# A change to a kernel

A Trainium2 kernel in raw Bass for eight cores. Each change is traced through the code before it is run; then its result is given, and at the end why.

## The inputs

From the reference program:

~~~python
D_MODEL = 1024
BATCH = 2
SEQ = 8192
DEPTH = 1
HEAD_DIM = 128
ATT_HEADS = 4
DILATED_PAIRS = ((128, 1), (512, 4), (2048, 16))
N_DIL_GROUPS = len(DILATED_PAIRS)
Q_W = N_DIL_GROUPS * ATT_HEADS * HEAD_DIM
KV_W = ATT_HEADS * HEAD_DIM
POOL_WINDOWS = (2, 4, 8, 16)
N_POOL_GROUPS = len(POOL_WINDOWS)
POOL_GROUP_DIM = 128
POOL_W = N_POOL_GROUPS * POOL_GROUP_DIM
MIX_W = KV_W + POOL_W
IN_W = Q_W + 2 * KV_W + POOL_W
BLOCK = 128
ROT_DIM = HEAD_DIM // 4
ROT_HALF = ROT_DIM // 2
ROPE_THETA = 500000.0
N_MEM = 256
X_HEADS = 4
X_W = X_HEADS * HEAD_DIM
D_FF = ((8 * D_MODEL // 3 + 255) // 256) * 256
EPS = 1e-6
NEG_INF = -1e30
kernel_name = "hybrid_pool_dilated_attn_block"
def setup_inputs(seed: int = 0) -> dict:
    key = jax.random.key(seed)
    ks = jax.random.split(key, 24)
    f32 = jnp.float32
    def w(k, shape, fan_in):
        return jax.random.normal(k, shape, f32) * (fan_in ** -0.5)
    def gain(k, shape):
        return 1.0 + 0.02 * jax.random.normal(k, shape, f32)
    x = jax.random.normal(ks[0], (BATCH, SEQ, D_MODEL), f32)
    mem = jax.random.normal(ks[1], (BATCH, N_MEM, D_MODEL), f32)
    offset = jax.random.randint(ks[2], (BATCH, 1), 0, 4096, dtype=jnp.int32)
    positions = jnp.arange(SEQ, dtype=jnp.int32)[None, :] + offset
    return {
        "x": x,
        "mem": mem,
        "positions": positions,
        "mix_norm_g": gain(ks[3], (DEPTH, D_MODEL)),
        "w_in": w(ks[4], (DEPTH, D_MODEL, IN_W), D_MODEL),
        "q_norm_g": gain(ks[5], (DEPTH, HEAD_DIM)),
        "k_norm_g": gain(ks[6], (DEPTH, HEAD_DIM)),
        "pool_w": w(ks[7], (DEPTH, N_POOL_GROUPS, POOL_GROUP_DIM, POOL_GROUP_DIM), POOL_GROUP_DIM),
        "pool_scale": gain(ks[8], (DEPTH, POOL_W)),
        "w_out": w(ks[9], (DEPTH, MIX_W, D_MODEL), MIX_W),
        "cross_norm_g": gain(ks[10], (DEPTH, D_MODEL)),
        "mem_norm_g": gain(ks[11], (DEPTH, D_MODEL)),
        "w_cq": w(ks[12], (DEPTH, D_MODEL, X_W), D_MODEL),
        "w_ckv": w(ks[13], (DEPTH, D_MODEL, 2 * X_W), D_MODEL),
        "cq_norm_g": gain(ks[14], (DEPTH, HEAD_DIM)),
        "ck_norm_g": gain(ks[15], (DEPTH, HEAD_DIM)),
        "w_co": w(ks[16], (DEPTH, X_W, D_MODEL), X_W),
        "ffn_norm_g": gain(ks[17], (DEPTH, D_MODEL)),
        "w_gate_up": w(ks[18], (DEPTH, D_MODEL, 2 * D_FF), D_MODEL),
        "w_down": w(ks[19], (DEPTH, D_FF, D_MODEL), D_FF),
    }
~~~

## The kernel

This version passes the check below. Parts that the changes do not touch are left out, as marked.

~~~python
import contextlib
import numpy as np
import concourse.bass as bass
import concourse.mybir as mybir
from concourse.bass_utils import run_bass_kernel_spmd
F32 = mybir.dt.float32
BF16 = mybir.dt.bfloat16
I32 = mybir.dt.int32
AF = mybir.ActivationFunctionType
ALU = mybir.AluOpType
EPOCH = 12000
NDMASEM = {"sp": 20, "pool": 6, "act": 4, "pe": 1, "dve": 1}
N_CORES = 8
TOK = 2048
HALO = 2048
D = 1024
DFF = 2816
PI = float(np.pi)
class Op:
    __slots__ = ("eng", "emit", "deps", "needs_inc", "is_dma", "sem", "val", "prev_val")
# ... lines 21 to 23 left out
        self.deps = []
# ... lines 25 to 29 left out
class Prog:
    ENGS = ("pe", "act", "dve", "pool", "sp")
    def __init__(self, nc):
        self.nc = nc
        self.streams = {e: [] for e in self.ENGS}
        self.last_w = {}
        self.readers = {}
    def _add(self, eng, emit, reads, writes, is_dma):
        o = Op(eng, emit, is_dma)
# ... lines 39 to 45 stand in the diff
                deps[id(w)] = w
        for k in writes:
            w = self.last_w.get(k)
            if w is not None:
                deps[id(w)] = w
            for rd in self.readers.get(k, ()):
                deps[id(rd)] = rd
        for r in reads:
            lst = self.readers.setdefault(r, [])
# ... lines 55 to 70 left out
    def op(self, eng, emit, reads=(), writes=()):
        return self._add(eng, emit, reads, writes, False)
# ... lines 73 to 76 left out
    def barrier(self):
        lasts = []
        for e in self.ENGS:
            st = self.streams[e]
# ... lines 81 to 99 left out
    def sync_on(self, src_engs, dst_engs):
        lasts = []
        for e in src_engs:
            st = self.streams[e]
# ... lines 104 to 122 left out
    def finalize_and_emit(self, final_wait_ops):
# ... lines 124 to 129 left out
        with contextlib.ExitStack() as es:
# ... lines 131 to 137 left out
            for e in self.ENGS:
# ... lines 139 to 141 left out
                for o in self.streams[e]:
                    if o.is_dma:
                        si = nd % NDMASEM[e]
                        nd += 1
                        o.sem = dma_sems[e][si]
# ... lines 147 to 154 left out
            def run_stream(e, eh):
                known = {}
                nw = 0
                for o in self.streams[e]:
                    waits = {}
                    for d in o.deps:
                        key = id(d.sem)
# ... lines 162 to 165 left out
                    if o.is_dma and o.prev_val > 0:
                        key = id(o.sem)
# ... lines 168 to 170 left out
                    for key, (s, v) in waits.items():
# ... lines 172 to 181 left out
                if e == "sp":
                    for o in final_wait_ops:
                        if known.get(id(o.sem), 0) < o.val:
                            eh.wait_ge(o.sem, o.val)
                            known[id(o.sem)] = o.val
# ... lines 187 to 205 left out
KB = 1024
C_CROSS, C_MEM, C_FFN, C_CQ, C_CK, C_MIX = 0, 8, 16, 24, 25, 26
C_CQS, C_EPS = 34, 35
NCOL = 36
SC = float(128.0 ** -0.5)
EPSV = 1e-6
DBG = {}
def build_program():
# ... lines 214 to 220 left out
    cols_d = dt("cols", [128, NCOL], F32)
    gain_d = dt("gains", [128, 256], F32)
    cb_d = dt("cb", [128, 128], F32)
    bm_d = dt("bm", [128, 1152], F32)
    mask_d = dt("masks", [128, 256 + 1024 + 4096], F32)
    w_in_d = dt("w_in_t", [6, 2, 128, 2048], F32)
    w_out_d = dt("w_out_t", [128, 8192], F32)
# ... lines 228 to 232 left out
    pw_d = dt("pool_w_t", [128, 512], F32)
    psc_d = dt("pool_s_b", [128, 512], F32)
    outT = dt("outT", [D, TOK], F32, "ExternalOutput")
    v_dram = dt("v_scr", [4, 2 * TOK, 128], BF16, "Internal")
    es = contextlib.ExitStack()
    with es:
        arena = es.enter_context(nc.sbuf_tensor("arena", [128, ARENA_BYTES // 4], F32))
        psall = es.enter_context(nc.psum_tensor("psall", [128, 8 * 512], F32))
        psb = [psall[:, i * 512:(i + 1) * 512] for i in range(8)]
        P = Prog(nc)
        def view(off, nelem, dtp):
            off = int(round(off * KB)) if isinstance(off, float) else off
            sz = 2 if dtp == BF16 else 4
            assert off % 32 == 0, off
            nb = nelem * sz
            assert nb % 4 == 0 and off + nb <= ARENA_BYTES, (off, nb)
            v = arena[:, off // 4:(off + nb) // 4]
            if dtp != F32:
                v = v.bitcast(dtp)
            return v
        def ap2(v, p0, npart, col0, dims):
            pstride = v.ap[0][0]
            return bass.AP(v.tensor, v.offset + p0 * pstride + col0, [[pstride, npart]] + [list(d) for d in dims])
        def MM(out, lhsT, rhs, start, stop, r, w):
            P.op("pe", lambda e: e.matmul(out, lhsT=lhsT, rhs=rhs, start=start, stop=stop), r, w)
        def TR(out, in_, r, w):
            P.op("pe", lambda e: e.transpose(out=out, in_=in_, identity=ident), r, w)
        def ACT(out, in_, func, r, w, bias=None, scale=None, acc=None):
            kw = {}
            if bias is not None:
                kw["bias"] = bias
            if scale is not None:
                kw["scale"] = scale
            if acc is not None:
                kw["accum_out"] = acc
            P.op("act", lambda e: e.activation(out=out, in_=in_, func=func, **kw), r, w)
        def TT(eng, out, in0, in1, op, r, w):
            P.op(eng, lambda e: e.tensor_tensor(out=out, in0=in0, in1=in1, op=op), r, w)
        def TS(eng, out, in0, s1, s2, op0, op1, r, w):
            if op1 is None:
                P.op(eng, lambda e: e.tensor_scalar(out=out, in0=in0, scalar1=s1, scalar2=None, op0=op0), r, w)
            else:
                P.op(eng, lambda e: e.tensor_scalar(out=out, in0=in0, scalar1=s1, scalar2=s2, op0=op0, op1=op1), r, w)
# ... lines 276 to 281 stand in the diff
            else:
                P.op(eng, lambda e: e.tensor_copy(out=out, in_=in_), r, w)
        def MEMSET(eng, out, val, w):
            P.op(eng, lambda e: e.memset(out, val), (), w)
        def DMA(q, out, in_, r, w, **kw):
            return P.dma(q, lambda e: e.dma_start(out=out, in_=in_, **kw), r, w)
        def WLOAD(out, in_, w, r=()):
            return P.dma("pool", lambda e: e.dma_start(out=out, in_=in_, max_dma_last_dim=4096), r, w)
        cols = view(0, NCOL, F32)
        ident = view(256, 128, BF16)
        ones = view(512, 128, BF16)
        Bedge = view(768, 128, BF16)
        gk = view(1 * KB, 128, F32)
        gq = view(1 * KB + 512, 128, F32)
        Bm = view(2 * KB, 1024, BF16)
        cosT = view(4 * KB, 512, F32)
        SS = view(6 * KB, 1024, F32)
        poolw = view(10 * KB, 512, BF16)
        stat = view(11 * KB, 256, F32)
        pooled = view(12 * KB, 4 * 2048, BF16)
# ... lines 302 to 304 left out
        wch = [view(108 * KB + c * 8 * KB, 4096, BF16) for c in range(6)]
        xb = [view(156 * KB + i * 8 * KB, 4096, BF16) for i in range(3)]
        Z = 181 * KB + 256
        qs = [view(Z + i * 2 * KB, 1024, BF16) for i in range(3)]
        rt1 = [view(Z + 6 * KB + i * 2 * KB, 256, F32) for i in range(2)]
        rt2 = [view(Z + 7 * KB + i * 2 * KB, 256, F32) for i in range(2)]
# ... lines 311 to 321 stand in the diff
        CONSTS = ["cols"]
        def xs(T, kc):
            b = T // 4
            return xb[(b + 2) % 3][:, (T % 4) * 1024 + kc * 128:(T % 4) * 1024 + kc * 128 + 128]
        def load_w(c, hf):
            n = 2 * load_w.order.index(c) + hf
            i = n % 4
            DMA("sp", wst[i], w_in_d[c, hf], [], [("ws", i)])
            return i
        load_w.order = [0, 1, 3, 4, 5, 2]
        def scale_w(c, hf, engs):
            i = (2 * load_w.order.index(c) + hf) % 4
            for k in range(4):
                kc = hf * 4 + k
                out = wch[c][:, kc * 512:(kc + 1) * 512]
                in_ = wst[i][:, k * 512:(k + 1) * 512]
                e = engs[k % len(engs)]
                if e == "act":
                    ACT(out, in_, AF.Copy, [("ws", i), "cols"], [("w", c, kc)], scale=col(C_MIX + kc))
                else:
                    TS(e, out, in_, col(C_MIX + kc), None, ALU.mult, None, [("ws", i), "cols"], [("w", c, kc)])
        def load_x(T0, n, r=()):
            b = T0 // 4
# ... lines 345 to 361 stand in the diff
        psc = view(22 * KB, 512, F32)
# ... lines 363 to 376 stand in the diff
        ang2 = view(19 * KB, 512, F32)
        CP("dve", posf, posi, ["posi"], ["posf"])
        TT("dve", ap2(ang, 0, 128, 0, [[16, 32], [1, 16]]), ap2(posf, 0, 128, 0, [[1, 32], [0, 16]]),
           ap2(invf, 0, 128, 0, [[0, 32], [1, 16]]), ALU.mult, ["posf", "invf"], ["ang"])
        C1 = 6.28125
        C2 = float(2 * np.pi - 6.28125)
        TS("dve", kf, ang, float(1.0 / (2 * np.pi)), None, ALU.mult, None, ["ang"], ["kf"])
        CP("dve", ki, kf, ["kf"], ["ki"])
        CP("dve", kf, ki, ["ki"], ["kf"])
        STT(ang, kf, -C1, ang, ALU.mult, ALU.add, ["kf", "ang"], ["ang"])
        STT(ang, kf, -C2, ang, ALU.mult, ALU.add, ["kf", "ang"], ["ang"])
        TS("dve", kf, ang, PI, -2 * PI, ALU.is_gt, ALU.mult, ["ang"], ["kf"])
        TT("dve", ang, ang, kf, ALU.add, ["ang", "kf"], ["ang"])
        TS("dve", kf, ang, -PI, 2 * PI, ALU.is_lt, ALU.mult, ["ang"], ["kf"])
        TT("dve", ang, ang, kf, ALU.add, ["ang", "kf"], ["ang"])
        ss3 = [[32, 32], [1, 16]]
        a3 = ap2(ang, 0, 128, 0, [[16, 32], [1, 16]])
        ACT(ap2(SS, 0, 128, 16, ss3), a3, AF.Sin, ["ang"], ["SS1"])
        ACT(ap2(SS, 0, 128, 0, ss3), a3, AF.Sin, ["ang"], ["SS0"], scale=-1.0)
        TS("dve", ang2, ang, PI / 2, None, ALU.add, None, ["ang"], ["ang2"])
# ... lines 397 to 406 stand in the diff
        bankc = {"n": 0}
        pend = {}
        def at(slot, f):
            pend.setdefault(slot, []).append(f)
        def run_slot(slot):
            for f in pend.pop(slot, ()):
                f()
        NB = 5
        def unit(T, c):
            bk = bankc["n"] % NB
            bankc["n"] += 1
            for kc in range(8):
                MM(psb[bk], xs(T, kc), wch[c][:, kc * 512:(kc + 1) * 512], kc == 0, kc == 7,
                   [("x", T), ("w", c, kc)], [("ps", bk)])
            return bk
        def gunit(T):
# ... lines 423 to 456 stand in the diff
                d3 = [[128, nh], [16, 2], [1, 16]]
                src = ap2(q_, 0, 128, 0, d3)
                swp = ap2(q_, 0, 128, 16, [[128, nh], [-16, 2], [1, 16]])
# ... lines 460 to 478 stand in the diff
                        CP("dve", o, i_, [("ps", b)], [("KT", h, T) for h in range(4)])
                    else:
                        jt = T - 16
                        o = ap2(QT[0][g], 0, 128, 8 * jt, [[10 * KB, 4], [128, 16], [1, 8]])
# ... lines 483 to 496 stand in the diff
                ACT(vst[i], psb[bk], AF.Copy, [("ps", bk), ("rr", T % 4)], [("vst", i)], scale=st(RR, T % 4))
                DMA("sp", v_dram[:, T * 128:(T + 1) * 128, :].rearrange("h t d -> t h d"),
                    vst[i].rearrange("p (h d) -> p h d", h=4), [("vst", i)], [("vd", T)])
            at(slot + 1, f)
        def u_post(slot, T, bk):
            i = T % 3
            def f():
                ACT(ust[i], psb[bk], AF.Copy, [("ps", bk), ("rr", T % 4)], [("ust", i)], scale=st(RR, T % 4))
            at(slot + 1, f)
            if T < 16:
                return
            def conv():
                first = T == 16
                ip = (T - 1) % 3
                for g in range(4):
# ... lines 512 to 545 stand in the diff
                bk = unit(T, 1)
# ... lines 547 to 590 stand in the diff
        wkeys = lambda cs: [("w", c, kc) for c in cs for kc in range(8)]
        vb_old = [[("x", T) for T in range(20, 28)], wkeys([2, 3, 4])]
        v16 = [view(VB[i], 4096, BF16) for i in range(2)]
        v4 = [view(VB[i] + 8 * KB, 2560, BF16) for i in range(2)]
        v1 = [view(VB[i] + 13 * KB, 17 * 128, BF16) for i in range(2)]
        attnT = view(108 * KB, 4 * 2048, BF16)
        mk1 = [mk1_0] + [view(142 * KB + i * 2 * KB, 1024, BF16) for i in range(3)]
# ... lines 598 to 608 stand in the diff
                allv, [("v16", i)] + old)
            DMA("sp", v4[i].rearrange("p (a c) -> p a c", a=5), vd[1536:4096].rearrange("(a p r) d -> p a (r d)", a=5, r=4),
                allv, [("v4", i)] + old)
            DMA("sp", v1[i].rearrange("p (a c) -> p a c", a=17), vd[1920:4096].rearrange("(a p) d -> p a d", a=17),
# ... lines 613 to 622 stand in the diff
            out = []
            kt = KT[h]
            vi = h % 2
            if g == 2:
                for m in range(4):
                    r = r4 + 4 * m
# ... lines 629 to 632 left out
            elif g == 1:
# ... lines 634 to 641 left out
            else:
                for k in [1, 3, 5, 7, 9, 11, 13, 15, 2, 4, 6, 8, 10, 12, 14, 0, 16]:
# ... lines 644 to 654 left out
                    out.append((pc, 4 * n, kt[:, c0:c0 + 128],
                                ap2(QT[h][0], 0, 128, r4 * 128 + i0, [[512, 4], [1, n]]),
                                v1[vi][:, k * 128:(k + 1) * 128], (i0, [[128, 4], [1, n]])))
            return out
        def S_stage(u):
            h, r4, g = units[u]
            sb = 2 * (u % 2)
            rk = [("KT", h, T) for T in range(32)] + [("QT", h, g, j) for j in range(16)]
            for (pc, n, kst, qmv, _, _) in s_items(h, r4, g):
                b = sb + pc // 512
# ... lines 665 to 671 stand in the diff
            elif g == 1:
                o, mk, mkey = Pt[pi], mk4, "mk4"
            else:
                o, mk, mkey = Pt[pi], mk1[r4], ("mk1", r4)
            TT("dve", o, o, mk, ALU.mult, [("pt", pi), mkey], [("pt", pi)])
        def PV_stage(u):
            h, r4, g = units[u]
            c = u // 3
            nb_, db_ = 4 + c % 2, 6 + c % 2
            pi = u % 4
            vi = h % 2
            pt = Pt[pi]
# ... lines 684 to 689 left out
            if g == 2:
                dens = [(ap2(pt, 0, 128, hf * 128, [[256, 4], [1, 128]]), 0, [[1, 512]]) for hf in range(2)]
            elif g == 1:
                dens = [(pt[:, 512:1024], 0, [[64, 2], [128, 4], [1, 64]]), (pt[:, 0:256], 32, [[128, 4], [1, 64]]),
                        (pt[:, 256:512], 0, [[96, 2], [128, 4], [1, 32]])]
            else:
                dens = [(pt[:, 0:512], 0, [[16, 8], [128, 4], [1, 16]]), (pt[:, 512:960], 8, [[16, 7], [128, 4], [1, 16]]),
                        (pt[:, 960:1024], 0, [[120, 2], [128, 4], [1, 8]])]
            for n_, (mv, oc, od) in enumerate(dens):
                MM(ap2(psb[db_], 0, 128, oc, od), ones, mv, first and n_ == 0, g == 0 and n_ == len(dens) - 1,
                   ["ones", ("pt", pi)], [("ps", db_)])
        def fin(c):
# ... lines 702 to 713 stand in the diff
            old = {0: [0], 1: [0, 1], 2: [1, 2], 3: [2, 3]}[tb]
            DMA("sp", hT[:, tb * 4096:(tb + 1) * 4096], xr_d[tb], (),
                [("hT", oc, tb) for oc in range(8)] + [k for s in old for k in slabkeys(s)])
# ... lines 717 to 726 stand in the diff
                if v % 3 == 2:
                    fin(v // 3)
                h, r4, g = units[v]
                if v == 1:
                    late_loads()
                if r4 == 3 and g == 0:
# ... lines 733 to 735 left out
        while pend:
            run_slot(min(pend))
# ... lines 738 to 743 left out
                def f(kc=kc):
                    ACT(rsq[kc % 4], src_kc(kc), AF.Square, srckeys, [("rsq", kc % 4)])
# ... lines 746 to 763 left out
        memn = view(Z + 16 * KB, 8 * 256, BF16)
        hn = view(124 * KB, 8 * TOK, BF16)
# ... lines 766 to 768 left out
        DMA("sp", memf, mem_d, (), ["memf"])
        WLOAD(wckv[:, 0:4096], w_ckv_d[:, 0:4096], [("wckv", 0)])
        WLOAD(wckv[:, 4096:8192], w_ckv_d[:, 4096:8192], [("wckv", 1)])
        WLOAD(wcq, w_cq_d, ["wcq"])
        WLOAD(wco, w_co_d, ["wco"])
        def hv(oc, tb):
# ... lines 775 to 782 stand in the diff
        def mem_rms_steps():
            th = []
            for kc in range(8):
                def f(kc=kc):
                    ACT(rsq[kc % 4][:, 0:256], memf[:, kc * 256:(kc + 1) * 256], AF.Square, ["memf"], [("rsq", kc % 4)])
                    MM(psb[7][:, 0:256], ones, rsq[kc % 4][:, 0:256], kc == 0, kc == 7, [("rsq", kc % 4), "ones"], [("ps", 7)])
                th.append(f)
            def g_():
                ACT(rsd[:, 0:256], psb[7][:, 0:256], AF.Ln, [("ps", 7), "eps"], ["rsd"], bias=col(C_EPS), scale=1.0 / D)
                ACT(rsd[:, 0:256], rsd[:, 0:256], AF.Exp, ["rsd"], ["rsd"], scale=-0.5)
# ... lines 793 to 799 left out
        n_ = 0
        hn3_pend = []
        for tb in range(5):
# ... lines 803 to 810 left out
            for oc in range(8):
                bank = n_ % 4
                n_ += 1
                for kc in range(8):
                    src, skeys = mix_src(kc, tb)
# ... lines 816 to 826 left out
        sqb = [view(Z + i * KB, 512, BF16) for i in range(2)]
# ... lines 828 to 890 left out
        def c_PV(k):
# ... lines 892 to 900 left out
            if mt == 1:
                rd = rdn[u_ % 2]
# ... lines 903 to 931 left out
        def issue_load(k):
# ... lines 933 to 936 left out
            else:
                old = [("qcT", h, t) for h in range(4) for t in range(4)] if wi == 0 else \
# ... lines 939 to 952 left out
        n_ = 0
        for tb in range(4):
# ... lines 955 to 1017 left out
        P.finalize_and_emit(final_ops)
        DBG["stats"] = P.stats
    return nc
def _tile_w(w, ncols_group):
    K, N = w.shape
    kc = K // 128
# ... lines 1024 to 1046 stand in the diff
    def ok(qrel):
        d = qrel[None, :] - k
        return ((d >= 0) & (d <= 128)).astype(f32)
    i = np.arange(128)
    m16 = np.concatenate([ok(i + 128) * halo, ok(i)], axis=1)
    m4 = np.zeros((128, 1024), f32)
    mm = np.arange(4)[:, None]
    place = {1: 512, 3: 768, 2: 0, 0: 256, 4: 384}
    for kt in range(5):
        n = np.arange(64) if 1 <= kt <= 3 else (np.arange(32) + 32 if kt == 0 else np.arange(32))
        q = (4 * n[None, :] + mm).reshape(-1)
        m4[:, place[kt]:place[kt] + q.size] = ok(q) * (halo if kt == 0 else f32(1.0))
    m1 = np.zeros((128, 4096), f32)
    for r4 in range(4):
# ... lines 1061 to 1072 left out
    return bm, np.concatenate([m16, m4, m1], axis=1)
_NC_CACHE = {}
def kernel(x, mem, positions, mix_norm_g, w_in, q_norm_g, k_norm_g, pool_w, pool_scale, w_out,
# ... lines 1076 to 1083 left out
    order = [(1536, 2048), (2048, 2560), (2560, 3072), (0, 512), (512, 1024), (1024, 1536)]
# ... lines 1085 to 1093 left out
        np.concatenate([gate_t.reshape(11, 128, 8, 256), up_t.reshape(11, 128, 8, 256)], axis=3).reshape(11, 128, 4096))
# ... lines 1095 to 1097 left out
    cols = np.zeros((128, NCOL), f32)
# ... lines 1099 to 1107 left out
    gains = np.concatenate([np.repeat(np.asarray(k_norm_g, f32).reshape(1, 128), 128, axis=0),
# ... lines 1109 to 1111 left out
    eye = np.eye(128, dtype=f32)
    tabs = {True: _tables(True), False: _tables(False)}
    in_maps = []
    for c in range(N_CORES):
        b = c // cpb
        s0 = (c % cpb) * TOK
        xa = np.zeros((HALO + TOK, D), f32)
        pp = np.zeros((HALO + TOK,), np.int32)
        if s0 > 0:
            xa[:HALO] = x[b, s0 - HALO:s0, :]
            pp[:HALO] = positions[b, s0 - HALO:s0]
# ... lines 1123 to 1129 stand in the diff
            "xt": xt, "xr": xr, "pos": np.ascontiguousarray(pp.reshape(32, 128).T), "invf": invf, "memt": memt, "cols": cols,
            "gains": gains, "cb": eye, "bm": bm, "masks": masks,
            "w_in_t": w_in_t, "w_out_t": w_out_t, "w_cq_t": w_cq_t, "w_ckv_t": w_ckv_t, "w_co_t": w_co_t,
            "w_gu_t": w_gu_t, "w_d_t": w_d_t, "pool_w_t": pool_w_t, "pool_s_b": pool_s_b,
        })
    if "nc" not in _NC_CACHE:
        _NC_CACHE["nc"] = build_program()
    nc = _NC_CACHE["nc"]
    res = run_bass_kernel_spmd(nc, in_maps, core_ids=list(range(N_CORES)))
    DBG["res"] = res
    out = np.empty((B, S, D), f32)
# ... lines 1141 to 1145 stand in the diff
~~~

## The check

Each version is built for the chip and then run in the instruction-level simulator with its race detector on. The run must end, and the outputs must be finite and agree with the reference within bounds. A version can fail by a data race, a semaphore race, a deadlock, NaN or inf, wrong values, a read of memory that it has not written, or a refusal by the build. The simulator fills memory that was never written with NaN and refuses most reads of bytes that still belong to an earlier tile.

## Change 1, to the kernel above

~~~diff
--- before.py
+++ after.py
@@ -39,7 +39,15 @@
         psr = [r for r in reads if isinstance(r, tuple) and r and r[0] in ("ps", "pss")]
         if psr:
             writes = list(writes) + psr
+        after = [k[1] for k in writes if isinstance(k, tuple) and k[0] == "~"]
+        writes = [k for k in writes if not (isinstance(k, tuple) and k[0] == "~")]
         deps = {}
+        for k in after:
+            w = self.last_w.get(k)
+            if w is not None:
+                deps[id(w)] = w
+            for rd in self.readers.get(k, ()):
+                deps[id(rd)] = rd
         for r in reads:
             w = self.last_w.get(r)
             if w is not None:
@@ -276,6 +284,10 @@
         def STT(out, in0, scalar, in1, op0, op1, r, w, acc=None):
             kw = {} if acc is None else {"accum_out": acc}
             P.op("dve", lambda e: e.scalar_tensor_tensor(out=out, in0=in0, scalar=scalar, in1=in1, op0=op0, op1=op1, **kw), r, w)
+        def RED(out, in_, r, w):
+            P.op("dve", lambda e: e.tensor_reduce(out=out, in_=in_, axis=mybir.AxisListType.X, op=ALU.add), r, w)
+        def RECIP(out, in_, r, w):
+            P.op("dve", lambda e: e.reciprocal(out=out, in_=in_), r, w)
         def CP(eng, out, in_, r, w):
             if eng == "act":
                 ACT(out, in_, AF.Copy, r, w)
@@ -311,11 +323,11 @@
         vst = [view(Z + 10 * KB + i * KB, 512, BF16) for i in range(4)]
         ust = [view(Z + 14 * KB + i * KB, 512, BF16) for i in range(3)]
         dst = [view(Z + 17 * KB + i * KB, 512, BF16) for i in range(2)]
-        junkA = view(Z + 19 * KB, 128, BF16)
-        junkD = view(Z + 19 * KB + 256, 128, BF16)
-        mk16 = view(202 * KB, 256, BF16)
-        mk4 = view(202 * KB + 512, 1024, BF16)
-        mk1_0 = view(204 * KB + 512, 1024, BF16)
+        sqb1 = [view(Z + 19 * KB + i * KB, 512, BF16) for i in range(2)]
+        junkD = view(Z + 21 * KB, 128, BF16)
+        mk16 = view(202 * KB + 512, 256, BF16)
+        mk4 = view(203 * KB, 1024, BF16)
+        mk1_0 = view(205 * KB, 1024, BF16)
         wst = [view(SLAB[i] + 8 * KB, 2048, F32) for i in range(4)]
         def col(i, p0=0, n=128):
             return cols[p0:p0 + n, i:i + 1]
@@ -345,17 +357,6 @@
             o = xb[(b + 2) % 3][:, (T0 % 4) * 1024:(T0 % 4 + n) * 1024].rearrange("p (t c) -> p t c", t=n)
             P.dma("pool", lambda e: e.dma_start(out=o, in_=xt_d[T0:T0 + n].rearrange("t p c -> p t c")), list(r),
                   [("x", T0 + t) for t in range(n)] + [("x", T0 + t - 12) for t in range(n)])
-        DMA("sp", cols, cols_d, (), ["cols"])
-        load_w(0, 0)
-        load_x(0, 1)
-        load_w(0, 1)
-        WLOAD(ident, cb_d, ["ident"])
-        load_x(1, 1)
-        load_x(2, 2)
-        load_w(1, 0)
-        load_w(1, 1)
-        MEMSET("dve", ones, 1.0, ["ones"])
-        P.op("dve", lambda e: e.memset(cols[:, C_EPS:C_EPS + 1], EPSV), ["cols"], ["eps"])
         posi = view(12 * KB, 32, I32)
         posf = view(12 * KB + 256, 32, F32)
         invf = view(12 * KB + 512, 16, F32)
@@ -363,14 +364,19 @@
         pwf = view(24 * KB, 512, F32)
         DMA("act", posi, pos_d, (), ["posi"])
         DMA("act", invf, invf_d, (), ["invf"])
+        DMA("sp", cols, cols_d, (), ["cols"])
+        load_w(0, 0)
+        load_x(0, 1)
+        load_w(0, 1)
+        WLOAD(ident, cb_d, ["ident"])
         DMA("act", view(1 * KB, 256, F32), gain_d, (), ["gains0"])
-        DMA("act", psc, psc_d, (), ["psc"])
-        DMA("act", pwf, pw_d, (), ["pwf"])
-        scale_w(0, 0, ["dve"])
-        scale_w(0, 1, ["dve"])
-        TS("dve", cols[:, C_CQS:C_CQS + 1], cols[:, C_CQ:C_CQ + 1], SC, None, ALU.mult, None, ["cols"], ["cqs"])
-        TS("dve", gq, gq, SC, None, ALU.mult, None, ["gains0"], ["gains"])
-        TT("dve", poolw, pwf, psc, ALU.mult, ["pwf", "psc"], ["poolw"])
+        load_x(1, 1)
+        load_x(2, 2)
+        load_w(1, 0)
+        load_w(1, 1)
+        load_x(4, 4, r=[("ws", 1)])
+        MEMSET("dve", ones, 1.0, ["ones"])
+        P.op("dve", lambda e: e.memset(cols[:, C_EPS:C_EPS + 1], EPSV), ["cols"], ["eps"])
         ang = view(13 * KB, 512, F32)
         kf = view(15 * KB, 512, F32)
         ki = view(17 * KB, 512, I32)
@@ -397,10 +403,12 @@
         TS("dve", kf, ang2, PI, -2 * PI, ALU.is_gt, ALU.mult, ["ang2"], ["kf"])
         TT("dve", ang2, ang2, kf, ALU.add, ["ang2", "kf"], ["ang2"])
         ACT(cosT, ang2, AF.Sin, ["ang2"], ["cosT"])
-        load_x(4, 4, r=[("ws", 1)])
-        WLOAD(view(2 * KB, 1024, BF16), bm_d[:, 0:1024], ["Bm"], r=[("ws", 3)])
-        WLOAD(Bedge, bm_d[:, 1024:1152], ["Bedge"], r=[("ws", 3)])
-        load_x(8, 4, r=[("ws", 3)])
+        scale_w(0, 0, ["dve", "act"])
+        scale_w(0, 1, ["dve", "act"])
+        load_w(3, 0)
+        load_w(3, 1)
+        TS("dve", cols[:, C_CQS:C_CQS + 1], cols[:, C_CQ:C_CQ + 1], SC, None, ALU.mult, None, ["cols"], ["cqs"])
+        TS("dve", gk, gk, float(128.0 ** 0.5), None, ALU.mult, None, ["gains0"], ["gains"])
         S0, RR, EP, SQ, RQ = 0, 32, 64, 96, 160
         def st(base, i, n=1):
             return stat[:, base + i:base + i + n]
@@ -423,34 +431,40 @@
             for kc in range(8):
                 MM(psb[7][:, 0:128], xs(T, kc), xs(T, kc), kc == 0, kc == 7, [("x", T)], [("ps", 7)])
             i = T % 4
-            STT(junkD, psb[7][:, 0:128], 1.0, ident, ALU.mult, ALU.mult, [("ps", 7), "ident"], ["junkD", ("s0", i)], acc=st(S0, i))
-            TS("dve", st(EP, i), st(S0, i), EPSV / D, EPSV * EPSV, ALU.mult, ALU.add, [("s0", i)], [("ep", i)])
-            ACT(st(RR, i), st(S0, i), AF.Ln, [("s0", i), "eps"], [("rr", i)], bias=col(C_EPS), scale=1.0 / D)
+            STT(junkD, psb[7][:, 0:128], 1.0 / D, ident, ALU.mult, ALU.mult, [("ps", 7), "ident"], [("s0", i)], acc=st(S0, i))
+            TS("dve", st(EP, i), st(S0, i), 128 * EPSV, 128 * EPSV * EPSV, ALU.mult, ALU.add, [("s0", i)], [("ep", i)])
+            ACT(st(RR, i), st(S0, i), AF.Ln, [("s0", i), "eps"], [("rr", i)], bias=col(C_EPS))
             ACT(st(RR, i), st(RR, i), AF.Exp, [("rr", i)], [("rr", i)], scale=-0.5)
-        qcnt = {"n": 0, "t": 0, "tr": 0}
+        qcnt = {"n": 0, "t": 0, "tr": 0, "c": 0}
+        def qk_norm(slot, bk, j):
+            n = qcnt["c"]
+            qcnt["c"] += 1
+            si, bi = qcnt["n"] % 4, n % 2
+            def f():
+                ACT(sqb1[bi], psb[bk], AF.Square, [("ps", bk)], [("sqb", bi)])
+                RED(st(SQ, si * 8 + j * 4, 4), sqb1[bi].rearrange("p (h d) -> p h d", h=4), [("sqb", bi)], [("ssq", si, j)])
+            at(slot + 1, f)
         def qk_pair(slot, T, items):
             p = qcnt["n"]
             qcnt["n"] += 1
             qi = p % 3
             si = p % 4
+            ti = T % 4
             nh = 4 * len(items)
-            ti = T % 4
             q_ = qs[qi]
-            def sqs(j):
-                bk = items[j][0]
-                for h in range(4):
-                    ACT(junkA, psb[bk][:, h * 128:(h + 1) * 128], AF.Square, [("ps", bk)], ["junkA", ("sqs", si)],
-                        acc=st(SQ, si * 8 + j * 4 + h))
             def lnexp():
                 a = st(RQ, si * 8, nh)
-                ACT(a, st(SQ, si * 8, nh), AF.Ln, [("sqs", si), ("ep", ti)], [("rq", si)], bias=st(EP, ti), scale=1.0 / 128)
+                ACT(a, st(SQ, si * 8, nh), AF.Ln, [("ssq", si, j) for j in range(len(items))] + [("ep", ti)], [("rq", si)],
+                    bias=st(EP, ti))
                 ACT(a, a, AF.Exp, [("rq", si)], [("rq", si)], scale=-0.5)
             def stts(j):
                 bk, kind, g = items[j]
                 gn = gq if kind == "q" else gk
                 for h in range(4):
                     STT(q_[:, j * 512 + h * 128:j * 512 + (h + 1) * 128], psb[bk][:, h * 128:(h + 1) * 128],
-                        st(RQ, si * 8 + j * 4 + h), gn, ALU.mult, ALU.mult, [("ps", bk), ("rq", si), "gains"], [("qs", qi)])
+                        st(RQ, si * 8 + j * 4 + h), gn, ALU.mult, ALU.mult, [("ps", bk), ("rq", si), "gains"], [("qs", qi, j, h)])
+            qkeys = [("qs", qi, j, h) for j in range(len(items)) for h in range(4)]
+            okeys = [("qs", qi, j, h) for j in range(2) for h in range(4)]
             def rope():
                 i = qcnt["t"] % 2
                 qcnt["t"] += 1
@@ -460,19 +474,17 @@
                 t3 = [[32, nh], [16, 2], [1, 16]]
                 cc = ap2(cosT, 0, 128, T * 16, [[0, nh], [0, 2], [1, 16]])
                 sn = ap2(SS, 0, 128, T * 32, [[0, nh], [16, 2], [1, 16]])
-                TT("pool", ap2(rt1[i], 0, 128, 0, t3), src, cc, ALU.mult, [("qs", qi), "cosT"], [("rt1", i)])
-                TT("pool", ap2(rt2[i], 0, 128, 0, t3), swp, sn, ALU.mult, [("qs", qi), "SS0", "SS1"], [("rt2", i)])
+                TT("pool", ap2(rt1[i], 0, 128, 0, t3), src, cc, ALU.mult, qkeys + ["cosT"], [("rt1", i)])
+                TT("pool", ap2(rt2[i], 0, 128, 0, t3), swp, sn, ALU.mult, qkeys + ["SS0", "SS1"], [("rt2", i)])
                 TT("pool", src, ap2(rt1[i], 0, 128, 0, t3), ap2(rt2[i], 0, 128, 0, t3), ALU.add,
-                   [("rt1", i), ("rt2", i)], [("qs", qi)])
+                   [("rt1", i), ("rt2", i)], qkeys)
             def trs():
                 b = 5 + qcnt["tr"] % 2
                 qcnt["tr"] += 1
                 pb = psb[b].bitcast(BF16)
                 for h in range(nh):
-                    TR(pb[:, h * 128:(h + 1) * 128], q_[:, h * 128:(h + 1) * 128], [("qs", qi), "ident"], [("ps", b)])
+                    TR(pb[:, h * 128:(h + 1) * 128], q_[:, h * 128:(h + 1) * 128], [("qs", qi, h // 4, h % 4), "ident"], [("ps", b)])
                 for j, (_, kind, g) in enumerate(items):
-                    for h2 in range(4):
-                        pass
                     if kind == "k":
                         o = ap2(KT[0], 0, 128, T * 128, [[10 * KB, 4], [1, 128]])
                         i_ = ap2(pb, 0, 128, j * 512, [[128, 4], [1, 128]])
@@ -483,14 +495,11 @@
                         i_ = ap2(pb, 0, 128, j * 512, [[128, 4], [1, 16], [16, 8]])
                         CP("act" if j == 0 else "dve", o, i_, [("ps", b)],
                            [("QT", h, g, jt) for h in range(4)] + ([("ws", i) for i in range(4)] if jt == 0 else []))
-            n = len(items)
-            for j in range(n):
-                at(slot + j + 1, lambda j=j: sqs(j))
-            at(slot + n, lnexp)
-            for j in range(n):
-                at(slot + n + (1 if n == 2 else 1), lambda j=j: stts(j))
-            at(slot + n + 1, rope)
-            at(slot + n + 4, trs)
+            at(slot + 1, lnexp)
+            for j in range(len(items)):
+                at(slot + 2, lambda j=j: stts(j))
+            at(slot + 2, rope)
+            at(slot + 5, trs)
         def v_post(slot, T, bk):
             i = T % 4
             def f():
@@ -512,34 +521,35 @@
                     o = psb[7][:, g * 128:(g + 1) * 128]
                     MM(o, ust[i][:, g * 128:(g + 1) * 128], Bm[:, (512 if first else 0) + g * 128:(512 if first else 0) + (g + 1) * 128],
                        True, False, [("ust", i), "Bm"], [("ps", 7)])
-                    MM(o[:, 0:16], ust[ip][:, g * 128:(g + 1) * 128], Bedge[:, g * 16:(g + 1) * 16],
+                    MM(ap2(psb[7], 0, 128, g * 128, [[8, 16]]), ust[ip][:, g * 128:(g + 1) * 128], Bedge[:, g * 16:(g + 1) * 16],
                        False, not first, [("ust", ip), "Bedge"], [("ps", 7)])
                     if first:
-                        MM(o[:, 0:16], ust[i][:, g * 128:(g + 1) * 128], Bedge[:, 64 + g * 16:64 + (g + 1) * 16],
+                        MM(ap2(psb[7], 0, 128, g * 128, [[8, 16]]), ust[i][:, g * 128:(g + 1) * 128], Bedge[:, 64 + g * 16:64 + (g + 1) * 16],
                            False, True, [("ust", i), "Bedge"], [("ps", 7)])
-                CP("dve", dst[T % 2], psb[7], [("ps", 7)], [("dst", T % 2)])
+                CP("act", dst[T % 2], psb[7], [("ps", 7)], [("dst", T % 2)])
             def pmm():
                 for g in range(4):
                     MM(psb[7][:, g * 128:(g + 1) * 128], poolw[:, g * 128:(g + 1) * 128], dst[T % 2][:, g * 128:(g + 1) * 128],
                        True, True, ["poolw", ("dst", T % 2)], [("ps", 7)])
-                o = ap2(pooled, 0, 128, (T - 16) * 128, [[2048, 4], [1, 128]])
+                o = ap2(pooled, 0, 128, (T - 16) * 8, [[2048, 4], [128, 16], [1, 8]])
                 old = ["ang", "ang2", "kf", "ki", "posi", "posf", "invf", "psc", "pwf"] if T == 16 else []
-                ACT(o, ap2(psb[7], 0, 128, 0, [[128, 4], [1, 128]]), AF.Copy, [("ps", 7)], [("pooled", T - 16)] + old)
+                ACT(o, ap2(psb[7], 0, 128, 0, [[128, 4], [8, 16], [1, 8]]), AF.Copy, [("ps", 7)], [("pooled", T - 16)] + old)
             at(slot + 2, conv)
             at(slot + 3, pmm)
         slot = 0
         for T in range(32):
             b = T // 4
-            if T % 4 == 1 and 2 <= b + 2 < 8 and b >= 1:
+            if T % 4 == 1 and b + 2 < 8:
                 load_x(4 * (b + 2), 4)
             gunit(T)
             if T == 0:
-                scale_w(1, 0, ["act", "dve"])
-                scale_w(1, 1, ["act", "dve"])
-                load_w(3, 0)
-                load_w(3, 1)
+                scale_w(1, 0, ["dve", "act"])
+                scale_w(1, 1, ["dve", "act"])
+                load_w(4, 0)
+                load_w(4, 1)
             if T < 16:
                 bk = unit(T, 0)
+                qk_norm(slot, bk, 0)
                 qk_pair(slot, T, [(bk, "k", 0)])
                 run_slot(slot)
                 slot += 1
@@ -547,44 +557,46 @@
                 v_post(slot, T, bk)
                 run_slot(slot)
                 slot += 1
-                if T in (5, 6):
-                    scale_w(3, T - 5, ["dve"])
-                    load_w(4, T - 5)
-                if T in (8, 9):
-                    scale_w(4, T - 8, ["dve"])
-                    load_w(5, T - 8)
-                if T in (11, 12):
-                    scale_w(5, T - 11, ["dve"])
-                    load_w(2, T - 11)
-                if T == 14:
-                    scale_w(2, 0, ["dve"])
-                    scale_w(2, 1, ["dve"])
+                if T in (3, 4):
+                    scale_w(3, T - 3, ["act", "dve", "act", "pool"])
+                    load_w(5, T - 3)
+                if T in (6, 7):
+                    scale_w(4, T - 6, ["act", "dve", "act", "pool"])
+                    load_w(2, T - 6)
+                if T == 8:
+                    DMA("sp", psc, psc_d, (), ["psc"])
+                    DMA("sp", pwf, pw_d, (), ["pwf"])
+                    WLOAD(view(2 * KB, 1024, BF16), bm_d[:, 0:1024], ["Bm"])
+                    WLOAD(Bedge, bm_d[:, 1024:1152], ["Bedge"])
+                if T in (10, 11):
+                    scale_w(5, T - 10, ["act", "dve", "act", "pool"])
+                if T in (13, 14):
+                    scale_w(2, T - 13, ["act", "dve", "act", "pool"])
+                if T == 15:
+                    TT("dve", poolw, pwf, psc, ALU.mult, ["pwf", "psc"], ["poolw"])
+            else:
+                if T == 18:
                     WLOAD(mk16, mask_d[:, 0:256], ["mk16"])
                     WLOAD(mk4, mask_d[:, 256:1280], ["mk4"])
                     WLOAD(mk1_0, mask_d[:, 1280:2304], [("mk1", 0)])
-                if T == 15:
-                    bk = unit(T, 2)
-                    u_post(slot, T, bk)
-                    run_slot(slot)
-                    slot += 1
-            else:
-                order = [("v",), ("q", 0), ("q", 1), ("q", 2), ("k",)] + ([("u",)] if T < 28 else [])
-                if T == 31:
-                    order = order[1:] + order[:1] + [("u", t) for t in range(28, 32)]
+                order = [("v",), ("q", 0), ("q", 1), ("q", 2), ("k",)]
+                order += [("u", t) for t in ([15, 16] if T == 16 else [T] if T < 28 else range(28, 32) if T == 31 else [])]
                 bks = {}
-                for n_, o in enumerate(order):
-                    c = {"k": 0, "v": 1, "u": 2}.get(o[0], 3 + (o[1] if len(o) > 1 else 0))
-                    Tu = o[1] if o[0] == "u" and len(o) > 1 else T
-                    bk = unit(Tu, c)
-                    bks[o] = bk
-                    if o == ("v",):
+                for o in order:
+                    c = {"k": 0, "v": 1, "u": 2}.get(o[0], 3 + o[-1] if o[0] == "q" else 0)
+                    bk = unit(o[1] if o[0] == "u" else T, c)
+                    if o[0] == "v":
                         v_post(slot, T, bk)
-                    elif o == ("q", 1):
-                        qk_pair(slot - 1, T, [(bks[("q", 0)], "q", 0), (bk, "q", 1)])
-                    elif o == ("k",):
-                        qk_pair(slot - 1, T, [(bks[("q", 2)], "q", 2), (bk, "k", 0)])
                     elif o[0] == "u":
-                        u_post(slot, Tu, bk)
+                        u_post(slot, o[1], bk)
+                    else:
+                        g = o[1] if o[0] == "q" else 0
+                        bks[o] = (bk, o[0], g)
+                        qk_norm(slot, bk, 0 if o in (("q", 0), ("q", 2)) else 1)
+                        if o == ("q", 1):
+                            qk_pair(slot, T, [bks[("q", 0)], bks[o]])
+                        elif o[0] == "k":
+                            qk_pair(slot, T, [bks[("q", 2)], bks[o]])
                     run_slot(slot)
                     slot += 1
         VB = [164 * KB, 124 * KB]
@@ -598,11 +610,11 @@
         Pt = [view(156 * KB + i * 2 * KB, 1024, BF16) for i in range(4)]
         rdt = [view(154 * KB, 512, F32), view(Z + 16 * KB, 512, F32)]
         wout = view(Z, 8192, BF16)
-        stage1_small = [("qs", i) for i in range(3)] + [("rt1", i) for i in range(2)] + [("rt2", i) for i in range(2)] + \
+        stage1_small = [("qs", i, j, h) for i in range(3) for j in range(2) for h in range(4)] + [("rt1", i) for i in range(2)] + [("rt2", i) for i in range(2)] + \
                        [("vst", i) for i in range(4)] + [("ust", i) for i in range(3)]
         def load_v(h):
             i = h % 2
-            old = vb_old[i] if h < 2 else []
+            old = [("~", k) for k in vb_old[i]] if h < 2 else []
             vd = v_dram[h]
             allv = [("vd", T) for T in range(32)]
             DMA("sp", v16[i].rearrange("p (a c) -> p a c", a=2), vd.rearrange("(a p r) d -> p a (r d)", a=2, r=16),
@@ -613,10 +625,10 @@
                 allv, [("v1", i)] + old)
         load_v(0)
         def late_loads():
-            WLOAD(view(142 * KB, 3072, BF16), mask_d[:, 2304:5376], [("mk1", i) for i in (1, 2, 3)] + wkeys([4, 5]))
+            WLOAD(view(142 * KB, 3072, BF16), mask_d[:, 2304:5376], [("mk1", i) for i in (1, 2, 3)] + [("~", k) for k in wkeys([4, 5])])
             load_v(1)
             for i in range(2):
-                WLOAD(wout[:, i * 4096:(i + 1) * 4096], w_out_d[:, i * 4096:(i + 1) * 4096], [("wout", i)] + stage1_small)
+                WLOAD(wout[:, i * 4096:(i + 1) * 4096], w_out_d[:, i * 4096:(i + 1) * 4096], [("wout", i)] + [("~", k) for k in stage1_small])
         units = [(h, r4, g) for h in range(4) for r4 in range(4) for g in (2, 1, 0)]
         first_num = set()
         def s_items(h, r4, g):
@@ -665,7 +677,7 @@
                 MM(psb[b][:, pc % 512: pc % 512 + n], kst, qmv, True, True, rk, [("ps", b)])
             pi = u % 4
             ACT(Pt[pi], psall[:, sb * 512:(sb + 2) * 512], AF.Exp, [("ps", sb), ("ps", sb + 1)],
-                [("pt", pi)] + ([("x", T) for T in range(28, 32)] if u < 4 else []))
+                [("pt", pi)] + ([("~", ("x", T)) for T in range(28, 32)] if u < 4 else []))
             if g == 2:
                 o = ap2(Pt[pi], 0, 128, 0, [[256, 4], [1, 256]])
                 mk, mkey = ap2(mk16, 0, 128, 0, [[0, 4], [1, 256]]), "mk16"
@@ -702,12 +714,11 @@
             h, r4 = c // 4, c % 4
             nb_, db_ = 4 + c % 2, 6 + c % 2
             rd = rdt[c % 2]
-            old = wkeys([5]) if c == 0 else ([("ust", i) for i in range(3)] + [("dst", i) for i in range(2)] if c == 1 else [])
-            ACT(rd, psb[db_], AF.Ln, [("ps", db_)], [("rd", c % 2)] + old)
-            ACT(rd, rd, AF.Exp, [("rd", c % 2)], [("rd", c % 2)], scale=-1.0)
-            o = ap2(attnT, 0, 128, h * 2048 + r4, [[4, 4], [16, 128]])
-            TT("dve", o, ap2(psb[nb_], 0, 128, 0, [[128, 4], [1, 128]]), ap2(rd, 0, 128, 0, [[128, 4], [1, 128]]), ALU.mult,
-               [("ps", nb_), ("rd", c % 2)], [("attnT", h, r4)] + (wkeys([0, 1]) if c == 0 else []))
+            old = [("~", k) for k in (wkeys([5]) if c == 0 else
+                                      [("ust", i) for i in range(3)] + [("dst", i) for i in range(2)] if c == 1 else [])]
+            RECIP(rd, psb[db_], [("ps", db_)], [("rd", c % 2)] + old)
+            TT("dve", attnT[:, h * 2048 + r4 * 512:h * 2048 + (r4 + 1) * 512], psb[nb_], rd, ALU.mult,
+               [("ps", nb_), ("rd", c % 2)], [("attnT", h, r4)] + ([("~", k) for k in wkeys([0, 1])] if c == 0 else []))
         hT = view(28 * KB, 4 * 4096, F32)
         slabkeys = lambda h: [("KT", h, T) for T in range(32)] + [("QT", h, g, j) for g in range(3) for j in range(16)]
         def load_h(tb):
@@ -717,10 +728,10 @@
         LAG = 2
         n_u = len(units)
         for u in range(n_u + LAG):
+            run_slot(slot)
+            slot += 1
             if u < n_u:
                 S_stage(u)
-            run_slot(slot)
-            slot += 1
             v = u - LAG
             if v >= 0:
                 PV_stage(v)
@@ -775,8 +786,8 @@
             return hT[:, tb * 4096 + oc * 512: tb * 4096 + (oc + 1) * 512]
         def mix_src(kc, tb):
             if kc < 4:
-                return attnT[:, kc * TOK + tb * 512: kc * TOK + tb * 512 + 512], [("attnT", kc, r) for r in range(4)]
-            return pooled[:, (kc - 4) * TOK + tb * 512:(kc - 4) * TOK + tb * 512 + 512], [("pooled", 4 * tb + j) for j in range(4)]
+                return attnT[:, kc * TOK + tb * 512: kc * TOK + tb * 512 + 512], [("attnT", kc, tb)]
+            return pooled[:, (kc - 4) * TOK + tb * 512:(kc - 4) * TOK + tb * 512 + 512], [("pooled", j) for j in range(16)]
         def hn_steps(tb):
             return rms_steps(lambda kc: hv(kc, tb), lambda kc: hn[:, kc * TOK + tb * 512: kc * TOK + tb * 512 + 512], C_CROSS,
                              [("hT", oc, tb) for oc in range(8)], lambda kc: [("hn", kc, tb)])
@@ -1024,23 +1035,26 @@
     ng = N // ncols_group
     t = w.reshape(kc, 128, ng, ncols_group).transpose(2, 1, 0, 3).reshape(ng, 128, kc * ncols_group)
     return np.ascontiguousarray(t)
+def _order(n):
+    return np.arange(n).reshape(n // 16, 4, 4).transpose(2, 1, 0).reshape(n)
 def _tables(first):
     f32 = np.float32
     t_in = np.arange(128)[:, None]
     t_out = np.arange(128)[None, :]
+    perm = _order(128)
     bm = np.zeros((128, 1152), f32)
     for g, w in enumerate((2, 4, 8, 16)):
         inside = ((t_in <= t_out) & (t_in > t_out - w)).astype(f32)
         eye = (t_in == t_out).astype(f32)
-        bm[:, g * 128:(g + 1) * 128] = inside * f32(1.0 / w) - eye
+        bm[:, g * 128:(g + 1) * 128] = (inside * f32(1.0 / w) - eye)[:, perm]
         cnt = np.minimum(np.arange(128) + 1, w) if first else np.full(128, w)
         inv = (f32(1.0) / cnt.astype(f32))[None, :]
         full = inside * inv - eye
         hi = (full.view(np.uint32) & np.uint32(0xFFFF0000)).view(f32)
-        bm[:, 512 + g * 128:512 + (g + 1) * 128] = hi
-        bm[0:32, 1024 + 64 + g * 16:1024 + 64 + (g + 1) * 16] = (full - hi)[0:32, 0:16]
+        bm[:, 512 + g * 128:512 + (g + 1) * 128] = hi[:, perm]
+        bm[0:32, 1024 + 64 + g * 16:1024 + 64 + (g + 1) * 16] = (full - hi)[0:32, perm[::8]]
         back = np.arange(96, 128)[:, None] - 128
-        edge = (back > np.arange(16)[None, :] - w).astype(f32) * f32(1.0 / w)
+        edge = (back > perm[::8][None, :] - w).astype(f32) * f32(1.0 / w)
         bm[96:128, 1024 + g * 16:1024 + (g + 1) * 16] = edge
     halo = f32(0.0) if first else f32(1.0)
     k = np.arange(128)[:, None]
@@ -1123,7 +1137,7 @@
         xa[HALO:] = x[b, s0:s0 + TOK, :]
         pp[HALO:] = positions[b, s0:s0 + TOK]
         xt = np.ascontiguousarray(xa.reshape(32, 128, 8, 128).transpose(0, 3, 2, 1).reshape(32, 128, 1024))
-        xr = np.ascontiguousarray(xa[HALO:].reshape(4, 512, 8, 128).transpose(0, 3, 2, 1).reshape(4, 128, 4096))
+        xr = np.ascontiguousarray(xa[HALO:][_order(TOK)].reshape(4, 512, 8, 128).transpose(0, 3, 2, 1).reshape(4, 128, 4096))
         memt = np.ascontiguousarray(mem[b].reshape(256, 8, 128).transpose(2, 1, 0).reshape(128, 2048))
         bm, masks = tabs[s0 == 0]
         in_maps.append({
@@ -1141,5 +1155,5 @@
     for c in range(N_CORES):
         b = c // cpb
         s0 = (c % cpb) * TOK
-        out[b, s0:s0 + TOK, :] = res.results[c]["outT"].T
+        out[b, s0 + _order(TOK), :] = res.results[c]["outT"].T
     return out
~~~

### Trace

1. The hunks, in order.
   - `_add`: keys `("~", k)` add dependencies on the last writer and readers of `k`, and do not take over `k`.
   - New helpers `RED` and `RECIP`. Views: `sqb1` at Z+19 KB, `junkD` at Z+21 KB, masks moved 512 bytes up.
   - Prologue: DMAs reordered, `psc`/`pwf`/`Bm`/`Bedge` loads moved to T==8, `load_x(8,4)` moved into the loop.
   - Norm: per-head accumulation becomes one Square plus a reduction; factors of 128 moved.
   - `qs` keys per head; pair posts at slots +1, +2, +5.
   - Conv columns permuted, `pooled` layout permuted.
   - Weight schedule, now also on pool; `u` of T=15 moved into T=16.
   - `fin` uses `RECIP` and writes `attnT` contiguously; `run_slot` precedes `S_stage`; `mix_src` keys change.
   - Host: `_order` on the pooling matrices, `xr` and the output.

2. Permutation. `_order(2048)` puts token 16i+4m+r at position 512r+128m+i. The old attnT column for PSUM column 128m+i was `h*2048 + r4 + 4m + 16i`; the new one is `r4*512 + 128m + i`. These agree. In a pooling tile, `_order(128)` puts token 16c+4b+a at 32a+8b+c. The global position is (4a+b)*128 + 8(T-16) + c, which is what `[[2048, 4], [128, 16], [1, 8]]` from offset (T-16)*8 writes. `xr` is permuted in the same way, and `out[b, s0 + _order(TOK), :]` undoes it. The printed mixing reads address the permuted positions consistently.

3. Edge columns. Tokens 0..15 have c=0, so they lie at positions 8k, and `perm[::8]` has 16 entries. The edge matmul writes `[[8, 16]]` from g*128, which is the same 16 columns. The first matmul of each g uses start=True over all 128 columns, so their written-bits are set and the strided ones add. The next g clears the bank's bits only after this g has finished. `pooled` is written by every tile into each token block, and `mix_src` now names all 16 `("pooled", j)`. This closes.

4. Norm arithmetic. S0 is now the mean square, through `1.0 / D` in the STT. RR is Ln(S0+eps) without scale: the same value. EP is 128*(eps*ms+eps²), and Ln takes the sum of squares plus EP, so rq is the old value over sqrt(128). `gk` is multiplied by sqrt(128). For q, the old SC is 1/sqrt(128), so an unscaled `gq` is right. For the zero halo of a first core, Ln sees 1.28e-10, finite. `gq` is read under key "gains", whose writer on dve waited for "gains0", the DMA covering both halves.

5. Is `si` the same in `qk_norm` and `qk_pair`? Both q0 and q1 norms read `qcnt["n"]` before the pair increments it, so both use p. q2 and k both see p+1. The q1 norm is registered at slot+1 before `lnexp` at slot+1. `lnexp` names both `ssq` keys. The reduction reads bf16 from SBUF and writes fp32 [128,4].

6. Does `junkD` without a key race? STT(T) reads bank 7; `_add` turns PSUM reads into writes, so the next gunit's matmuls wait for it, and STT(T+1) waits for those matmuls. The two writes are ordered by that chain.

7. Banks and `qs`. With NB=5, q0 computed at slot s is read by `stts` at s+3, and its bank is reused by the unit at s+5. `qs` index p%3: for T<16 pairs come every 2 slots, `trs` at s+5, next user's `stts` at s+8. At T≥16 the third next pair is at least 7 slots on. Every head key is written by `stts`, rewritten by `rope` through `qkeys`, and read by its transpose.

8. x buffers. At T=1 block 2 loads into xb[1], not used before. At T=5 block 3 goes into xb[2], with keys x 0..3. At T=17 block 6 overwrites block 3; `unit(15, 2)` is issued in T=16 and reads `("x", 15)`, one of the overwritten keys, so the load waits for it. `rr` index 3 for T=15 is rewritten only by gunit(19).

9. ust. T=15 writes ust[0], T=16 ust[1], and conv(16) reads 1 and 0. At T=31, with u28 at slot s: f30 writes ust[0] at s+3, conv28 read it at s+2. f31 writes ust[1] at s+4, conv29 read it at s+3. No clobber.

10. Weight staging. Indices by n%4: c3 uses 0,1; c4 uses 2,3; c5 uses 0,1; c2 uses 2,3. Each load follows the scaling of the previous holder: `load_w(5, T-3)` after `scale_w(3, T-3)`, `load_w(2, T-6)` after `scale_w(4, T-6)`. The last scaling is at T=14, and the jt==0 QT copies write all four `ws` keys, pool's readers included. Pool's `tensor_scalar` touches SBUF only, which that engine may do.

11. psc and pwf at 22..26 KB do not meet ang2 (19..21 KB). `poolw` is formed at T=15, and the first pooled write names "psc" and "pwf" among its old keys.

12. End of stage one. With the last k at slot sk, four u slots follow and slot is sk+5 on entering the attention loop. `trs` is due at sk+5, and `run_slot` now precedes `S_stage(0)`, so KT for T=31 is written in program order first. f31 is also at sk+5, conv31 at sk+6, pmm31 at sk+7, in u=2 before `PV_stage(0)`. Bank 7 is keyed throughout.

13. Do the "~" keys lose an ordering? They would if a real user of the old key came later. `late_loads` is issued at u=3, after all pending work. load_v(0) covers x 20..27 (xb[1], xb[2]), all issued. Pt takes xb[0], which holds x 28..31, for each of u=0..3. attnT's first write waits on w0 and w1, and later ones follow on dve. rdt[1] spans Z+16..18 KB: ust[2] and dst[0], both listed; sqb1 starts at Z+19.

14. `mix_src` now names only `("attnT", kc, tb)`. That block is columns tb*512.., exactly what r4==tb writes, so every read has its writer. Block tb=0 no longer waits for fin(15). hn overlays rdt[0] (154..156 KB) only at kc=7, tb=2 and 3; tb=2 waits for fin(14), the last user of rdt[0]. memn overlays rdt[1], read by fin(15)'s dve multiply; the bank-7 sums wait for `RECIP`, and memn's writer is left out.

15. `RECIP` reads fp32 PSUM and writes SBUF on dve, legal. Each query attends to itself, so the denominator is positive. The multiply has one PSUM input.

16. Space. mk16 ends at 203 KB, mk4 at 205 KB, mk1_0 at 205*1024+2048 = 211,968 bytes, against 211,456 before. junkD is 202.25..202.5 KB, clear of mk16. `ARENA_BYTES` is left out. The Trainium skill's SBUF page gives about 208 KiB (212,992 bytes) usable, so the chip has room; the declared value cannot be checked.

17. Weighing. No printed line yields a fault. The riskiest new accesses are the relaxed attnT key and the "~" keys; the first is closed by `attnT[:, h * 2048 + r4 * 512:...]` matching tb, the second by the late position of the loads. What remains is the unseen arena size and memn's writer. The forecast is a pass.

Verdict before the run: it passes the check (chance of passing: 82 in 100).

### Result

The version passed the check.

## Why change 1 passed

A near version read memory that it had not written, or went out of bounds:

~~~text
RuntimeError: Attempt to read data for sbuf tensor arena (id: 6) accessed memory that's partially uninitialized
~~~

From that version to this one:

~~~diff
--- before.py
+++ after.py
@@ -729,8 +729,8 @@
         n_u = len(units)
         for u in range(n_u + LAG):
+            run_slot(slot)
+            slot += 1
             if u < n_u:
                 S_stage(u)
-            run_slot(slot)
-            slot += 1
             v = u - LAG
             if v >= 0:
~~~

`_add` takes dependencies only from accesses already recorded, so a writer must be emitted before its reader; this rule comes from the code. At T=31 the old order ended `k, v, u28..u31`. With `k` in slot sk, its transposes were due at (sk-1)+2+4 = sk+5, the slot of `u31`, so they ran before the attention loop. The change puts `v` first, so `u31` is slot sk+4. `at(slot + 5, trs)` still means sk+5, which is now the first slot of the attention loop.

`run_slot(slot)` now stands before `S_stage(u)`, so `trs` writes `("KT", h, 31)` and `("QT", h, 2, 15)` before `S_stage(0)` reads them.

The near version differs only there. It emits `S_stage(0)` first, when those keys have no writer and hence no wait. The message says `arena` is "partially uninitialized". The bytes are likely the group 2 QT columns of tile 15, which are columns 120 to 127 of each 128; KT columns 3968 to 4095 are unwritten too; the message names neither. The passing kernel also called `S_stage` first, and was protected by the extra `v` slot after `k`.

On a chip. No chip run of this version is shown, and a pass in the simulator leaves that open.

The trace in hindsight. The forecast was right. Step 12 decided it: four `u` slots follow the last `k`, `trs` falls at sk+5, and `run_slot` now comes first. Step 17 ranks the `attnT` and "~" keys as riskiest and passes over this place, though step 12 had closed it. Steps 14 and 16 rest on left-out lines, memn's writer and `ARENA_BYTES`; the pass settles both for the checker. Step 14 also does not mention that `hn` at 124 KB overlays `v16[1]`, `v4[1]`, `v1[1]` and `mk1`; on the printed lines PE order covers these, since the tb=0 sums follow every PV matmul.

To carry over. When a software-pipelined schedule reorders or drops a slot at the end of a stage, recount the slot in which the last deferred writer is emitted and check that the next stage's first reader is emitted after it, since this kernel's tracker sees only accesses recorded earlier.
